# A change to a kernel

A Trainium2 kernel in raw Bass. Each change is traced through the code before it is run; then its result is given, and at the end why.

## The inputs

From the reference program:

~~~python
D_MODEL = 1024
BATCH = 1
SEQ = 1024
DEPTH = 1
S5_WIDTH = 512
S5_GROUP = 16
S5_GROUPS = S5_WIDTH // S5_GROUP
S5_STATE = 64
SGU_WIDTH = 512
SGU_HEADS = 4
SGU_HEAD_DIM = SGU_WIDTH // SGU_HEADS
SGU_CHUNK = 128
N_GROUPS = 4
EXPERTS_PER_GROUP = 8
N_EXPERTS = N_GROUPS * EXPERTS_PER_GROUP
TOP_K = 2
D_EXPERT = 512
MOE_BLOCK = 128
PLE_DIM = 256
IN_COLS = S5_WIDTH + 2 * SGU_WIDTH + 2 * D_MODEL
EPS = 1e-6
kernel_name = "hybrid_s5_sgu_hiermoe_ple"
~~~

The reference program's inputs, by name, type and shape:

~~~text
x: float32 [1, 1024, 1024]
p: float32 [1, 1, 1024, 256]
norm_mix: float32 [1, 1024]
w_in: float32 [1, 1024, 3584]
s5_a_re: float32 [1, 32, 64]
s5_a_im: float32 [1, 32, 64]
s5_log_dt: float32 [1, 32]
s5_b_re: float32 [1, 32, 64, 16]
s5_b_im: float32 [1, 32, 64, 16]
s5_c_re: float32 [1, 32, 16, 64]
s5_c_im: float32 [1, 32, 16, 64]
s5_d: float32 [1, 512]
w_glu: float32 [1, 512, 2048]
sgu_norm: float32 [1, 512]
sgu_w: float32 [1, 4, 128, 128]
sgu_b: float32 [1, 4, 128]
w_sgu_proj: float32 [1, 512, 1024]
w_out: float32 [1, 1024, 1024]
norm_ffn: float32 [1, 1024]
w_router_group: float32 [1, 1024, 4]
b_router_group: float32 [1, 4]
w_router_expert: float32 [1, 1024, 32]
b_router_expert: float32 [1, 32]
w_expert_gate: float32 [1, 32, 1024, 512]
w_expert_up: float32 [1, 32, 1024, 512]
w_expert_down: float32 [1, 32, 512, 1024]
norm_ple: float32 [1, 1024]
w_ple_gate: float32 [1, 1024, 1024]
w_ple_proj: float32 [1, 256, 1024]
norm_final: float32 [1024]
~~~

## The kernel

This version passes the check below. Parts that the changes do not touch are left out, as marked.

~~~python
import math
from contextlib import ExitStack
import concourse.bass as bass
from concourse import mybir
from concourse.alu_op_type import AluOpType as ALU
F32, F32R, I32, U32 = mybir.dt.float32, mybir.dt.float32r, mybir.dt.int32, mybir.dt.uint32
ACT = mybir.ActivationFunctionType
AX = mybir.AxisListType
P = 128
D = 1024
KD = D // P
SEQ = 1024
# ... lines 13 to 16 left out
FT = S5W // P
# ... lines 18 to 31 left out
class Counted:
    def __init__(self, eng, sem):
        self.eng, self.sem, self.base, self.n = eng, sem, 0, 0
# ... lines 35 to 37 left out
    def settle(self):
        self.eng.wait_ge(self.sem, self.base + self.n)
# ... lines 40 to 59 left out
def tile_pair_loop(eng, first, second, counted=None, per=0):
    first(0, 0)
    with eng.Fori(0, NT // 2 - 1) as i:
# ... lines 63 to 73 left out
def complex_product(eng, step, out_re, out_im, a_re, a_im, b_re, b_im, tmp0, tmp1):
    step.did(eng.tensor_tensor(tmp0, a_re, b_re, ALU.mult))
    step.did(eng.tensor_tensor(tmp1, a_im, b_im, ALU.mult))
    step.settle()
    step.did(eng.tensor_tensor(out_re, tmp0, tmp1, ALU.subtract))
    step.settle()
    step.did(eng.tensor_tensor(tmp0, a_re, b_im, ALU.mult))
    step.did(eng.tensor_tensor(tmp1, a_im, b_re, ALU.mult))
    step.settle()
    step.did(eng.tensor_tensor(out_im, tmp0, tmp1, ALU.add))
    step.settle()
def unit_length(eng, step, c, s, tmp0, tmp1):
    step.did(eng.tensor_tensor(tmp0, c, c, ALU.mult))
    step.did(eng.tensor_tensor(tmp1, s, s, ALU.mult))
    step.settle()
    step.did(eng.tensor_tensor(tmp0, tmp0, tmp1, ALU.add))
    step.settle()
    step.did(eng.tensor_scalar(tmp0, tmp0, -0.5, 1.5, ALU.mult, ALU.add))
    step.settle()
    step.did(eng.tensor_tensor(c, c, tmp0, ALU.mult))
    step.did(eng.tensor_tensor(s, s, tmp0, ALU.mult))
    step.settle()
def exponential(vec, step, out, x, t0, t1, t2, whole):
    def op(ins):
        step.did(ins)
        step.settle()
    op(vec.tensor_scalar(t0, x, -87.0, 88.0, ALU.max, ALU.min))
    op(vec.tensor_scalar(t1, t0, 1.0 / math.log(2.0), MAGIC, ALU.mult, ALU.add))
    op(vec.tensor_scalar(t1, t1, MAGIC, None, ALU.subtract))
    op(vec.scalar_tensor_tensor(t0, t1, -LN2HI, t0, ALU.mult, ALU.add))
    op(vec.scalar_tensor_tensor(t0, t1, -LN2LO, t0, ALU.mult, ALU.add))
    op(vec.tensor_scalar(t2, t0, 1.0 / math.factorial(7), None, ALU.mult))
    for k in range(6, 0, -1):
        op(vec.scalar_tensor_tensor(t2, t2, 1.0 / math.factorial(k), t0, ALU.add, ALU.mult))
    op(vec.tensor_scalar(t2, t2, 1.0, None, ALU.add))
    op(vec.tensor_scalar(whole, t1, 127.0, None, ALU.add))
    op(vec.tensor_scalar(whole, whole, 23, None, ALU.logical_shift_left))
    op(vec.tensor_tensor(out, t2, whole.bitcast(F32), ALU.mult))
def setup_block(nc, m, ins, dr):
    at, sem = m.at, m.sem
    xn_hi = at("xn_hi", [P, KD, SEQ], 0, F32R)
    xn_lo = at("xn_lo", [P, KD, SEQ], 32, F32R)
    e_re = at("e_re", [P, PAIRS, P], 64)
    e_im = at("e_im", [P, PAIRS, P], 72)
    o_re = at("o_re", [P, PAIRS, 9, GC], 80)
    o_im = at("o_im", [P, PAIRS, 9, GC], 89)
    w_re = at("w_re", [P, PAIRS, P], 98)
    w_im = at("w_im", [P, PAIRS, P], 106)
    ident = at("ident", [P, P], 207.25)
    mag8 = at("mag8", [P, PAIRS], 196.5)
    kpad = at("kpad", [GC, GROUPS, 15 * GC], 114)
    x = at("x_rows", [P, NT, D], 146)
    t9a = at("t9a", [P, PAIRS * 9 * GC], 178)
    t9b = at("t9b", [P, PAIRS * 9 * GC], 187)
    par = at("par", [P, P], 196.75)
    ldt = at("ldt", [P, 2], 197.25)
    par_t = at("par_t", [P, 96], 197.5)
    small = at("small", [P, 24, PAIRS], 198)
    whole = at("whole", [P, PAIRS], 199.5, I32)
    pw_re = at("pw_re", [P, PAIRS, 9], 200)
    pw_im = at("pw_im", [P, PAIRS, 9], 200.75)
    b_re = at("b_re", [P, PAIRS, GC], 201.5)
    b_im = at("b_im", [P, PAIRS, GC], 202.5)
    bb_re = at("bb_re", [P, PAIRS, GC], 203.5)
    bb_im = at("bb_im", [P, PAIRS, GC], 204.5)
    c_re = at("c_re", [P, PAIRS, GC], 205.5)
    ssq = at("ssq", [P, NT], 206.75)
    rstd = at("rstd", [P, NT], 206.875)
    gmix = at("gmix", [P, KD], 207)
    c_im = at("c_im", [P, PAIRS, GC], 144)
    zk = at("zk", [P, 4, PAIRS], 145)
    craw = at("craw", [P, 2, FT, 2, NS], 114)
    wt0 = at("wt0", [P, PAIRS, 64], 146)
    wt1 = at("wt1", [P, PAIRS, 64], 150)
    TILES = FT + 1
    columns = [f * P for f in range(FT)] + [2 * S5W]
    p_raw = at("a_p_raw", [P, TILES, KD, P], 122)
    p_hi, p_lo = at("a_p_hi", [P, 2, KD, P], 154, F32R), at("a_p_lo", [P, 2, KD, P], 162, F32R)
    p_out = at("a_p_out", [P, 2, SEQ], 170)
    s_const, s_par, s_b, s_c, s_x, s_g = (sem(f"a_{n}") for n in ("const", "par", "b", "c", "x", "g"))
    v_step, g_step, a_step = sem("a_v_step"), sem("a_g_step"), sem("a_a_step")
    s_cleared, s_par_in, s_par_t = sem("a_cleared"), sem("a_par_in"), sem("a_par_t")
    s_ct, s_phase, s_sin, s_ang = sem("a_ct"), sem("a_phase"), sem("a_sin"), sem("a_ang")
    s_e_made, s_et, s_et_copied = sem("a_e_made"), sem("a_et"), sem("a_et_copied")
    s_k_ready, s_k, s_k_copied, s_kd = sem("a_k_ready"), sem("a_k"), sem("a_k_copied"), sem("a_kd")
    s_sq, s_inv, s_xs, s_xt, s_hi, s_lo = (sem(f"a_{n}") for n in ("sq", "inv", "xs", "xt", "hi", "lo"))
# ... lines 160 to 165 stand in the diff
        block = local.enter_context(nc.Block())
        @block.sync
        def _(sp):
            xv = ins["x"][0].rearrange("(c p) d -> p c d", p=NT)
            for p in range(NT):
                sp.dma_start(x[:, p, :], xv[p]).then_inc(s_x, 16)
            sp.wait_ge(s_sq, 1)
            w_v = ins["w_in"][0].rearrange("(k p) c -> p k c", p=P)
            for f, col in enumerate(columns):
                sp.dma_start(p_raw[:, f, :, :], w_v[:, :, col:col + P]).then_inc(s_p_raw, 16)
            sp.wait_ge(s_powers, 1)
            for s in range(2):
                col = 2 * S5W + (s + 1) * P
                sp.dma_start(next_raw[:, s, :, :], w_v[:, :, col:col + P]).then_inc(s_next_raw[s], 16)
            sp.wait_ge(s_k_copied, GROUPS // 4)
            sp.dma_start(dr["kpad"], kpad[:, :, :]).then_inc(s_kd, 16)
            sp.wait_ge(s_kd, 16)
        @block.gpsimd
        def _(gp):
            step = Counted(gp, g_step)
            gp.memset(par[:, :], 0.0).then_inc(s_cleared, 1)
            step.did(gp.memset(ident[:, :], 0.0))
            step.settle()
            gp.affine_select(out=ident[:, :], in_=ident[:, :], compare_op=ALU.not_equal, fill=1.0, base=0,
                             pattern=[[-1, P]], channel_multiplier=1).then_inc(s_const, 1)
# ... lines 191 to 198 stand in the diff
                shape = [P, PAIRS, n]
                complex_product(gp, step, w_re[:, :, n:2 * n], w_im[:, :, n:2 * n],
                                w_re[:, :, 0:n], w_im[:, :, 0:n],
                                bc(zr.unsqueeze(2), shape), bc(zi.unsqueeze(2), shape),
                                wt0[:, :, 0:n], wt1[:, :, 0:n])
                if 2 * n < P:
# ... lines 205 to 210 stand in the diff
        @block.scalar
        def _(act):
            step = Counted(act, a_step)
            act.wait_ge(s_cleared, 1)
            pair_rows = lambda a: a[0].rearrange("(q h) n -> q (h n)", h=2)
            act.dma_start(par[0:16, :], pair_rows(ins["s5_a_re"])).then_inc(s_par, 16)
            act.dma_start(par[32:48, :], pair_rows(ins["s5_a_im"])).then_inc(s_par, 16)
            act.dma_start(ldt[64:80, :], ins["s5_log_dt"][0].rearrange("(q h) -> q h", h=2)).then_inc(s_par, 16)
            for i, name in enumerate(("s5_c_re", "s5_c_im")):
                for h in range(2):
                    act.dma_start(craw[:, i, :, h, :],
                                  ins[name][0].rearrange("(f g) c n -> (g c) f n", f=FT)).then_inc(s_c, 16)
            with nc.allow_non_contiguous_dma(reason="short vectors, channels across partitions"):
                act.dma_start(gmix[:, :], ins["norm_mix"][0].rearrange("(k p) -> p k", p=P)).then_inc(s_g, 16)
            act.dma_start(b_re[:, :, :], ins["s5_b_re"][0].rearrange("(q h) n c -> (h n) q c", h=2)).then_inc(s_b, 16)
            act.dma_start(b_im[:, :, :], ins["s5_b_im"][0].rearrange("(q h) n c -> (h n) q c", h=2)).then_inc(s_b, 16)
            for p in range(NT):
                if p == 0:
                    act.wait_ge(s_x, 16 * NT)
                step.did(act.activation(t9a[:, 0:D], x[:, p, :], ACT.Square, accum_out=ssq[:, p:p + 1]))
                step.settle()
            act.nop().then_inc(s_sq, 1)
            act.wait_ge(s_inv, 1)
            step.did(act.activation(rstd[:, :], rstd[:, :], ACT.Sqrt))
            step.settle()
            for p in range(NT):
                act.activation(x[:, p, :], x[:, p, :], ACT.Copy, scale=rstd[:, p:p + 1]).then_inc(s_xs, 1)
            act.wait_ge(s_g, 16)
            for n in range(2 * KD):
                k, half = n // 2, n % 2
                act.wait_ge(s_xt, n + 1)
                act.activation(xn_hi[:, k, half * HALF:(half + 1) * HALF], ps[:, n % 4, :], ACT.Copy,
                               scale=gmix[:, k:k + 1]).then_inc(s_hi, 1)
            act.wait_ge(s_ang, 1)
            step.did(act.activation(small[:, 2, :], small[:, 0, :], ACT.Sin))
            step.did(act.activation(small[:, 3, :], small[:, 1, :], ACT.Sin))
            step.settle()
            act.nop().then_inc(s_sin, 1)
            def weights_high(f):
                if f >= 2:
                    act.wait_ge(s_p_mm, 2 * f - 2)
                act.activation(p_hi[:, f % 2, :, :], p_raw[:, f, :, :], ACT.Copy).then_inc(s_p_hi, 1)
            act.wait_ge(s_xt, 2 * KD)
            act.wait_ge(s_p_raw, 16 * TILES)
            weights_high(0)
            weights_high(1)
            for f in range(TILES):
                if f >= 2:
                    act.wait_ge(s_p_out[f % 2], 16 * (f // 2))
                for half in range(2):
                    act.wait_ge(s_p_mm, 2 * f + half + 1)
                    act.activation(p_out[:, f % 2, half * HALF:(half + 1) * HALF], ps[:, P_BANK[f % 2] + half, :],
                                   ACT.Copy).then_inc(s_p_ev, 1)
                if f + 2 < TILES:
                    weights_high(f + 2)
                act.wait_ge(s_p_ev, 2 * f + 2)
                act.dma_start(dr["proj"][f * P:(f + 1) * P, :], p_out[:, f % 2, :]).then_inc(s_p_out[f % 2], 16)
            for s in range(2):
                act.wait_ge(s_p_out[s], 16 * ((TILES + 1 - s) // 2))
        @block.vector
        def _(vec):
            step = Counted(vec, v_step)
            def op(instruction):
                step.did(instruction)
                step.settle()
            tt, ts, stt = vec.tensor_tensor, vec.tensor_scalar, vec.scalar_tensor_tensor
            s = lambda i: small[:, i, :]
            vec.wait_ge(s_par, 48)
            op(vec.tensor_copy(par[64:80, :].rearrange("q (h n) -> q h n", h=2),
                               bc(ldt[64:80, :].unsqueeze(2), [16, 2, NS])))
            vec.nop().then_inc(s_par_in, 1)
            vec.wait_ge(s_par_t, 1)
            op(vec.tensor_copy(par_t[:, :], ps[:, 7, 0:96]))
            are, aim, ldt_t = par_t[:, 0:16], par_t[:, 32:48], par_t[:, 64:80]
            dt, mag, ang = s(4), s(5), s(6)
            exponential(vec, step, dt, ldt_t, s(10), s(11), s(12), whole[:, :])
            op(tt(s(13), are, dt, ALU.mult))
            exponential(vec, step, mag, s(13), s(10), s(11), s(12), whole[:, :])
            op(tt(ang, aim, dt, ALU.mult))
            op(ts(s(10), ang, 1.0 / (2.0 * math.pi), MAGIC, ALU.mult, ALU.add))
            op(ts(s(10), s(10), MAGIC, None, ALU.subtract))
            op(stt(s(0), s(10), -PI2A, ang, ALU.mult, ALU.add))
            op(stt(s(0), s(10), -PI2B, s(0), ALU.mult, ALU.add))
            op(stt(s(0), s(10), -PI2C, s(0), ALU.mult, ALU.add))
            op(ts(s(0), s(0), 3.1415925, -3.1415925, ALU.min, ALU.max))
            op(ts(s(1), s(0), 0.5, None, ALU.mult))
            vec.nop().then_inc(s_ang, 1)
            vec.wait_ge(s_sq, 1)
            op(ts(rstd[:, :], ssq[:, :], 1.0 / D, EPS, ALU.mult, ALU.add))
            vec.reciprocal(rstd[:, :], rstd[:, :]).then_inc(s_inv, 1)
            vec.wait_ge(s_ct, 1)
            for i, c in enumerate((c_re, c_im)):
                for h in range(2):
                    src = ps[64 * h:64 * h + 64, 5 + i, :].rearrange("n (q h c) -> n q h c", h=2, c=GC)[:, :, h, :]
                    op(vec.tensor_copy(c[64 * h:64 * h + 64, :, :], src))
            for n in range(2 * KD):
                k, half = n // 2, n % 2
                col = slice(half * HALF, (half + 1) * HALF)
# ... lines 309 to 319 stand in the diff
            op(ts(cs, s(10), -2.0, 1.0, ALU.mult, ALU.add))
            unit_length(vec, step, cs, sn, s(10), s(11))
            op(vec.memset(pw_re[:, :, 0:1], 1.0))
            op(vec.memset(pw_im[:, :, 0:1], 0.0))
            lb_re, lb_im = pw_re[:, :, 1], pw_im[:, :, 1]
            op(tt(lb_re, mag, cs, ALU.mult))
            op(tt(lb_im, mag, sn, ALU.mult))
            src_r, src_i = cs, sn
            for i, (dst_r, dst_i) in enumerate(((s(14), s(15)), (s(16), s(17)), (zk[:, 0, :], zk[:, 1, :]))):
                complex_product(vec, step, dst_r, dst_i, src_r, src_i, src_r, src_i, s(10), s(11))
                src_r, src_i = dst_r, dst_i
# ... lines 331 to 337 stand in the diff
                                pw_re[:, :, 1:n + 1], pw_im[:, :, 1:n + 1],
# ... lines 339 to 345 stand in the diff
            op(tt(s(10), s(10), s(11), ALU.add))
            op(vec.reciprocal(s(9), s(10)))
            op(tt(s(10), s(8), are, ALU.mult))
            op(tt(s(11), lb_im, aim, ALU.mult))
            op(tt(s(10), s(10), s(11), ALU.add))
            op(tt(s(18), s(10), s(9), ALU.mult))
            op(tt(s(10), lb_im, are, ALU.mult))
# ... lines 353 to 365 stand in the diff
                pr, pi = bc(pw_re[:, q, :].unsqueeze(3), shape), bc(pw_im[:, q, :].unsqueeze(3), shape)
                cr, ci = bc(c_re[:, q, :].unsqueeze(2), shape), bc(c_im[:, q, :].unsqueeze(2), shape)
                view = lambda t: t[:, 0:PAIRS // 2 * 9 * GC].rearrange("p (q k c) -> p q k c", k=9, c=GC)
                complex_product(vec, step, o_re[:, q, :, :], o_im[:, q, :, :], pr, pi, cr, ci, view(t9a), view(t9b))
                op(ts(o_im[:, q, :, :], o_im[:, q, :, :], -1.0, None, ALU.mult))
                vec.nop().then_inc(s_k_ready, 1)
            shape = [P, PAIRS, NT, GC]
            pr, pi = (bc(w[:, :, 0:NT].unsqueeze(3), shape) for w in (pw_re, pw_im))
            br, bi = bc(bb_re[:, :, :].unsqueeze(2), shape), bc(bb_im[:, :, :].unsqueeze(2), shape)
            view = lambda t: t[:, 0:PAIRS * P].rearrange("p (q k c) -> p q k c", k=NT, c=GC)
            e4 = lambda t: t[:, :, :].rearrange("p q (k c) -> p q k c", c=GC)
            complex_product(vec, step, e4(e_re), e4(e_im), pr, pi, br, bi, view(t9a), view(t9b))
            vec.nop().then_inc(s_e_made, 1)
            op(vec.memset(kpad[:, :, 0:7 * GC], 0.0))
            kpad_v = kpad[:, :, :].rearrange("c (q h) w -> c q h w", h=2)
            for n in range(GROUPS // 4):
                a, h = n // 2, n % 2
                vec.wait_ge(s_k, n + 1)
                vec.tensor_copy(kpad_v[:, 4 * a:4 * a + 4, h, 7 * GC:],
                                ps[0:GC, 4 + n % 2, :].rearrange("c (g w) -> c g w", g=4)).then_inc(s_k_copied, 1)
            for n in range(2 * PAIRS // 4):
                vec.wait_ge(s_et, n + 1)
                e = (e_re, e_im)[n // (PAIRS // 4)]
                q = n % (PAIRS // 4) * 4
                vec.tensor_copy(e[:, q:q + 4, :], ps[:, n % 2, :].rearrange("p (q c) -> p q c", q=4)).then_inc(s_et_copied, 1)
        @block.tensor
        def _(pe):
            pe.wait_ge(s_const, 1)
            pe.wait_ge(s_par_in, 1)
            pe.transpose(ps[:, 7, 0:96], par[0:96, :], ident[0:96, 0:96]).then_inc(s_par_t, 1)
            pe.wait_ge(s_c, 64)
            for i in range(2):
                for f in range(FT):
                    last = pe.transpose(ps[:, 5 + i, f * P:(f + 1) * P],
                                        craw[:, i, f, :, :].rearrange("p h n -> p (h n)"), ident[:, :])
            last.then_inc(s_ct, 1)
            pe.wait_ge(s_xs, NT)
            for n in range(2 * KD):
                k, half = n // 2, n % 2
                if n >= 4:
                    pe.wait_ge(s_lo, n - 3)
                for j in range(4):
                    last = pe.transpose(ps[:, n % 4, j * P:(j + 1) * P],
                                        x[:, half * 4 + j, k * P:(k + 1) * P], ident[:, :])
                last.then_inc(s_xt, 1)
            pe.wait_ge(s_lo, 2 * KD)
            def project(f):
                pe.wait_ge(s_p_lo, f + 1)
                for half in range(2):
                    col = slice(half * HALF, (half + 1) * HALF)
                    if f >= 2:
                        pe.wait_ge(s_p_ev, 2 * f + half - 3)
                    bank = ps[:, P_BANK[f % 2] + half, :]
                    for k in range(KD):
                        pe.matmul(bank, p_hi[:, f % 2, k, :], xn_hi[:, k, col], start=k == 0, stop=False)
                        pe.matmul(bank, p_hi[:, f % 2, k, :], xn_lo[:, k, col], start=False, stop=False)
                        last = pe.matmul(bank, p_lo[:, f % 2, k, :], xn_hi[:, k, col], start=False, stop=k == KD - 1)
                    last.then_inc(s_p_mm, 1)
            project(0)
            project(1)
            project(2)
            project(3)
            project(4)
            for n in range(GROUPS // 4):
                h = n % 2
                pe.wait_ge(s_k_ready, 1 if n < GROUPS // 8 else 2)
                if n >= 2:
                    pe.wait_ge(s_k_copied, n - 1)
                for j in range(4):
                    q, rows = n // 2 * 4 + j, slice(64 * h, 64 * h + 64)
                    dst = ps[0:GC, 4 + n % 2, j * P:(j + 1) * P]
                    taps = [o[rows, q, 0:NT, :].rearrange("p k c -> p (k c)") for o in (o_re, o_im)]
                    pe.matmul(dst, bb_re[rows, q, :], taps[0], start=True, stop=False)
                    last = pe.matmul(dst, bb_im[rows, q, :], taps[1], start=False, stop=True)
                last.then_inc(s_k, 1)
            pe.wait_ge(s_e_made, 1)
            for n in range(2 * PAIRS // 4):
                e = (e_re, e_im)[n // (PAIRS // 4)]
                if n >= 2:
                    pe.wait_ge(s_et_copied, n - 1)
                for j in range(4):
                    last = pe.transpose(ps[:, n % 2, j * P:(j + 1) * P], e[:, n % (PAIRS // 4) * 4 + j, :], ident[:, :])
                last.then_inc(s_et, 1)
    return dict(xn_hi=xn_hi, xn_lo=xn_lo, e_re=e_re, e_im=e_im, o_re=o_re, o_im=o_im, w_re=w_re, w_im=w_im,
                ident=ident, mag8=mag8, next_raw=next_raw, s_next_raw=s_next_raw)
def project_block(nc, m, ins, dr, t):
    at, sem = m.at, m.sem
    xn_hi, xn_lo, w_re, w_im, mag8 = t["xn_hi"], t["xn_lo"], t["w_re"], t["w_im"], t["mag8"]
    e_re, e_im, o_re, o_im = t["e_re"], t["e_im"], t["o_re"], t["o_im"]
    toep = at("toep", [P, GROUPS, P], 64)
    u = at("s5_in", [P, GROUPS, P], 114)
    h_re = at("h_re", [P, PAIRS, P], 130)
    h_im = at("h_im", [P, PAIRS, P], 138)
    raw, s_raw = t["next_raw"], t["s_next_raw"]
    w_hi = at("p_w_hi", [P, 2, KD, P], 154, F32R)
    w_lo = at("p_w_lo", [P, 2, KD, P], 162, F32R)
# ... lines 462 to 476 left out
    with ExitStack() as local:
# ... lines 478 to 500 left out
        def _(gp):
            for i in range(TURNS):
                for s in range(2):
                    gp.wait_ge(s_hi, i * 2 + (s + 1))
                    gp.tensor_tensor(w_lo[:, s, :, :], raw[:, s, :, :], w_hi[:, s, :, :].bitcast(F32),
                                     ALU.subtract).then_inc(s_split, 1)
# ... lines 507 to 522 left out
                for half in range(2):
                    act.wait_ge(s_acc, i * 4 + (2 * s + half + 1))
                    target = u_first if 2 * i + s == FT - 1 else out[:, s, :]
                    act.activation(target[:, half * HALF:(half + 1) * HALF], ps[:, 2 * s + half, :],
                                   ACT.Copy).then_inc(s_acc_free, 1)
                if 2 * i + s == FT - 1:
                    return
                act.wait_ge(s_acc_free, i * 4 + (4 + 2 * s + 2))
                rows = S5W + (i * 2 + s + 1) * P
                act.dma_start(dr["proj"][rows:rows + P, :], out[:, s, :]).then_inc(s_stored[s], 16)
            high(0, 0, first=True)
            high(0, 1, first=True)
            for i in range(TURNS - 1):
                for s in range(2):
                    evacuate(i, s)
                    high(i + 1, s)
            for s in range(2):
                evacuate(TURNS - 1, s)
        @block.vector
        def _(vec):
            step = Counted(vec, v_step)
            step.did(vec.memset(h_re[:, :, 0:1], 0.0))
            step.did(vec.memset(h_im[:, :, 0:1], 0.0))
            t0, t1, f_re, f_im = (tmp[:, i, :, :] for i in range(4))
            def product(out, a, b, c, d, op, x, y):
                step.did(vec.tensor_tensor(x, a, b, ALU.mult))
                step.did(vec.tensor_tensor(y, c, d, ALU.mult))
                step.settle()
                step.did(vec.tensor_tensor(out, x, y, op))
                step.settle()
            for a in range(PAIRS // 4):
                wr, wi = quad(w_re, a), quad(w_im, a)
                er, ei = (ps[:, 4 + 2 * (a % 2) + i, :].rearrange("p (q k) -> p q k", q=4) for i in range(2))
                vec.wait_ge(s_e, a + 1)
                product(f_re, er, wr, ei, wi, ALU.add, t0, t1)
                product(f_im, ei, wr, er, wi, ALU.subtract, t0, t1)
                vec.nop().then_inc(s_e_read, 1)
                for g, f in ((t0, f_re), (t1, f_im)):
                    for j in range(4):
                        decay = bc(mag8[:, 4 * a + j:4 * a + j + 1], [P, P])
                        step.did(vec.tensor_tensor_scan(g[:, j, :], decay, f[:, j, :], 0.0, ALU.mult, ALU.add))
                step.settle()
                cut, late = slice(0, P - 1), slice(1, P)
                g_re, g_im, wr, wi = t0[:, :, cut], t1[:, :, cut], wr[:, :, cut], wi[:, :, cut]
                x, y = f_re[:, :, cut], f_im[:, :, cut]
                product(quad(h_re, a)[:, :, late], g_re, wr, g_im, wi, ALU.subtract, x, y)
                product(quad(h_im, a)[:, :, late], g_re, wi, g_im, wr, ALU.add, x, y)
                vec.nop().then_inc(s_h, 1)
            u_v = u[:, :, :].rearrange("p (q h) k -> p q h k", h=2)
            for n in range(GROUPS // 4):
                vec.wait_ge(s_y, n + 1)
                vec.tensor_copy(u_v[:, n // 2 * 4:n // 2 * 4 + 4, n % 2, :],
                                ps[:, 4 + n % 4, :].rearrange("p (q k) -> p q k", q=4)).then_inc(s_y_out, 1)
        @block.tensor
        def _(pe):
            pe.nop().then_inc(s_acc_free, 4)
            def tile(i, s):
                pe.wait_ge(s_split, i * 2 + (s + 1))
                for half in range(2):
                    col = slice(half * HALF, (half + 1) * HALF)
                    pe.wait_ge(s_acc_free, i * 4 + (2 * s + half + 1))
                    bank = ps[:, 2 * s + half, :]
                    for k in range(KD):
                        pe.matmul(bank, w_hi[:, s, k, :], xn_hi[:, k, col], start=k == 0, stop=False)
                        pe.matmul(bank, w_hi[:, s, k, :], xn_lo[:, k, col], start=False, stop=False)
                        last = pe.matmul(bank, w_lo[:, s, k, :], xn_hi[:, k, col], start=False, stop=k == KD - 1)
                    last.then_inc(s_acc, 1)
            def state_inputs(a):
                if a >= 2:
                    pe.wait_ge(s_e_read, a - 1)
                for i, e in enumerate((e_re, e_im)):
                    for j in range(4):
                        for h in range(2):
                            q, rows = 4 * a + j, slice(64 * h, 64 * h + 64)
                            last = pe.matmul(ps[rows, 4 + 2 * (a % 2) + i, j * P:(j + 1) * P], e[:, q, rows],
                                             u[:, 2 * q + h, :], start=True, stop=True)
                last.then_inc(s_e, 1)
            tile(0, 0)
            pe.wait_ge(s_u, 16 * NT)
            state_inputs(0)
            state_inputs(1)
            tile(0, 1)
            state_inputs(2)
            tile(1, 0)
            state_inputs(3)
            tile(1, 1)
            pe.wait_ge(s_toep, 16 * NT)
            pe.wait_ge(s_h, PAIRS // 4)
            for n in range(GROUPS // 4):
                h = n % 2
                rows = slice(64 * h, 64 * h + 64)
                if n >= 4:
                    pe.wait_ge(s_y_out, n - 3)
                for j in range(4):
                    q = n // 2 * 4 + j
                    bank = ps[:, 4 + n % 4, j * P:(j + 1) * P]
                    pe.matmul(bank, toep[:, 2 * q + h, :], u[:, 2 * q + h, :], start=True, stop=False)
                    for o, hs in ((o_re, h_re), (o_im, h_im)):
                        last = pe.matmul(bank, o[rows, q, 1:9, :].rearrange("p k c -> p (k c)"), hs[rows, q, :],
                                         start=False, stop=hs is h_im)
                last.then_inc(s_y, 1)
    return dict(v=v, u_first=u_first, bn=bn, nw=nw, dskip=dskip, s_v=s_v, s_small=s_small)
def gating_block(nc, m, ins, dr, t):
    at, sem = m.at, m.sem
    ident = t["ident"]
    y_hi, y_lo = at("y_hi", [P, FT, SEQ], 64, F32R), at("y_lo", [P, FT, SEQ], 80, F32R)
    us_hi, us_lo = at("us_hi", [P, FT, SEQ], 96, F32R), at("us_lo", [P, FT, SEQ], 112, F32R)
    v, bn, nw, dskip, s_v, s_small = (t[n] for n in ("v", "bn", "nw", "dskip", "s_v", "s_small"))
    u = at("u_cm", [P, HEADS, SEQ], 128)
    yc, xs = at("y_conv", [P, FT, SEQ], 80), at("x_s5", [P, FT, SEQ], 64)
    v_tm = at("v_tm", [P, NT, HEADS, P], 162)
    wn, wp, ws_t = at("ws_rows", [P, HEADS, P], 144), at("ws_perm", [P, HEADS, P], 178), at("ws_t", [P, HEADS, P], 180)
    vst, vh = at("v_slice", [P, 2, HEADS, P], 182), at("v_norm", [P, 2, HEADS, P], 186)
    bp = at("b_perm", [P, HEADS, P], 192)
    xn_hi, xn_lo = t["xn_hi"], t["xn_lo"]
    u_raw = at("u_raw", [P, FT, KD, P], 96)
    FIRST = 2
    uw_hi, uw_lo = at("u_w_hi", [P, 2, KD, P], 112, F32R), at("u_w_lo", [P, 2, KD, P], 120, F32R)
    U_BANK = 6
    s_u_hi, s_u_lo, s_u_mm = sem("c_u_hi"), sem("c_u_lo"), sem("c_u_mm")
    tmp = at("c_tmp", [P, 4, HEADS * P], 197)
    ssq = at("c_ssq", [P, NT, HEADS], 205.25)
    rstd = at("c_rstd", [P, NT, HEADS], 205.5)
    s_u = [sem(f"c_u{f}") for f in range(FT)]
    s_w, s_yc, s_masked, s_wp, s_wt, s_t, s_g, s_y_hi, s_y, s_gu, s_vst, s_vt, s_sq, s_v_done, \
        s_inv, s_rstd, s_vh, s_mix, s_us, v_step, g_step = (sem(f"c_{n}") for n in (
            "w", "yc", "masked", "wp", "wt", "t", "g", "y_hi", "y", "gu", "vst", "vt", "sq",
            "v_done", "inv", "rstd", "vh", "mix", "us", "v_step", "g_step"))
    Y_POOL = 2
    chunk = lambda cm, k: cm[:, :, :].rearrange("c h (p j) -> c h p j", p=NT)[:, :, :, bass.ds(k * SC, SC)]
    phased = lambda ap: ap.rearrange("c h (p j) -> c h p j", p=NT)
    permuted = lambda ap: ap.rearrange("a h (c p) -> a h p c", p=NT)
    with ExitStack() as local:
        ps = local.enter_context(nc.psum_tensor("c_ps", [P, 8, HALF], F32))
        block = local.enter_context(nc.Block())
        @block.sync
        def _(sp):
            rows = lambda ap: ap.rearrange("(f p) s -> p f s", p=P)
            sp.dma_start(wn[:, :, :], ins["sgu_w"][0].rearrange("h t s -> t h s")).then_inc(s_w, 16)
            for f in range(1, FT):
                sp.dma_start(u_raw[:, f, :, :], ins["w_in"][0].rearrange("(k p) c -> p k c", p=P)
                             [:, :, S5W + f * P:S5W + (f + 1) * P]).then_inc(s_u[f], 16)
            sp.dma_start(yc[:, :, :], rows(dr["y"])).then_inc(s_yc, 16)
            sp.dma_start(xs[:, :, :], rows(dr["proj"][0:S5W, :])).then_inc(s_yc, 16)
        @block.gpsimd
        def _(gp):
            gp.wait_ge(s_w, 16)
            gp.affine_select(out=wn[:, :, :], in_=wn[:, :, :], compare_op=ALU.is_ge, fill=0.0, base=0,
                             pattern=[[0, HEADS], [-1, P]], channel_multiplier=1).then_inc(s_masked, 1)
            for f in range(1, FT):
                gp.wait_ge(s_u_hi, f)
                gp.tensor_tensor(uw_lo[:, f % 2, :, :], u_raw[:, f, :, :], uw_hi[:, f % 2, :, :].bitcast(F32),
                                 ALU.subtract).then_inc(s_u_lo, 1)
            step = Counted(gp, g_step)
            gp.wait_ge(s_small, 48)
            gp.wait_ge(s_gu, FIRST)
            gp.wait_ge(s_rstd, 1)
            with gp.Fori(0, NT // 2) as i:
                step.loop_body(i, 2)
                for s in range(2):
                    k = i * 2 + s
                    gp.wait_ge(s_mix, i * 2 + (s + 1))
                    step.did(gp.tensor_tensor(vh[:, s, :, :], v_tm[:, k, :, :],
                                              bc(rstd[:, k, :].unsqueeze(2), [P, HEADS, P]), ALU.mult))
                    step.settle()
                    gp.tensor_tensor(vh[:, s, :, :], vh[:, s, :, :], nw[:, :, :], ALU.mult).then_inc(s_vh, 1)
            step.loop_end(NT // 2)
            for f in range(Y_POOL):
                gp.wait_ge(s_y_hi, f + 1)
                gp.tensor_tensor(y_lo[:, f, :], yc[:, f, :], y_hi[:, f, :].bitcast(F32), ALU.subtract).then_inc(s_y, 1)
# ... lines 693 to 731 left out
        def _(vec):
# ... lines 733 to 755 left out
            with vec.Fori(0, NT // 2) as i:
                step.loop_body(i, 2 * 3)
                for s in range(2):
# ... lines 759 to 768 left out
                    vec.tensor_tensor(chunk(us_lo, k), phased(full), chunk(us_hi, k).bitcast(F32),
                                      ALU.subtract).then_inc(s_us, 1)
            step.loop_end(NT // 2)
            for f in range(Y_POOL, FT):
                vec.wait_ge(s_y_hi, f + 1)
                vec.tensor_tensor(y_lo[:, f, :], yc[:, f, :], y_hi[:, f, :].bitcast(F32), ALU.subtract).then_inc(s_y, 1)
# ... lines 775 to 817 left out
def merge_block(nc, m, ins, dr, t):
# ... lines 819 to 846 left out
    with ExitStack() as local:
# ... lines 848 to 883 left out
        def _(gp):
            gp.memset(zero[:, :], 0.0).then_inc(s_zero, 1)
            with gp.Fori(0, KD) as i:
                for r, j in enumerate(ORDER):
                    sl = slice(START[j], START[j] + DEPTH[j])
                    gp.wait_ge(s_hi, i * 5 + (r + 1))
                    gp.tensor_tensor(w_lo[:, sl, :], raw[:, sl, :], w_hi[:, sl, :].bitcast(F32),
                                     ALU.subtract).then_inc(s_split, 1)
            for k in range(WO_POOL):
                gp.wait_ge(s_wo_hi, k + 1)
                gp.tensor_tensor(wo_lo[:, k, :], wo_raw[:, k, :], wo_hi[:, k, :].bitcast(F32), ALU.subtract).then_inc(s_wo_lo, 1)
# ... lines 895 to 924 left out
        def _(vec):
# ... lines 926 to 950 left out
            for k in range(WO_POOL, KD):
                vec.wait_ge(s_wo_hi, k + 1)
                vec.tensor_tensor(wo_lo[:, k, :], wo_raw[:, k, :], wo_hi[:, k, :].bitcast(F32), ALU.subtract).then_inc(s_wo_lo, 1)
# ... lines 954 to 982 left out
def mixer_out_block(nc, m, ins, dr, t):
# ... lines 984 to 997 left out
    s_x, s_par, s_mg_hi, s_mg_split, s_mm, s_h, s_inv, s_rstd, s_xt, s_xtt, s_ev, s_rt, \
# ... lines 999 to 1003 left out
    with ExitStack() as local:
# ... lines 1005 to 1007 left out
        def _(sp):
# ... lines 1009 to 1013 left out
            def store(n, s):
                sp.wait_ge(s_xt, n + 1)
# ... lines 1016 to 1037 left out
        def _(gp):
            gp.nop().then_inc(s_mg_split, 2)
            with gp.Fori(0, NT // 2) as i:
                for s in range(2):
                    gp.wait_ge(s_mg_hi, i * 2 + (s + 1))
                    gp.tensor_tensor(mg_lo[:, s, :, :], mg[:, s, :, :], mg_hi[:, s, :, :].bitcast(F32),
                                     ALU.subtract).then_inc(s_mg_split, 1)
# ... lines 1045 to 1075 left out
        def _(vec):
# ... lines 1077 to 1081 left out
            def residual_and_norm(n, s):
# ... lines 1083 to 1096 left out
                vec.scalar_tensor_tensor(xt[:, s, :], row, rstd[:, one], g[:, :], ALU.mult, ALU.mult).then_inc(s_xt, 1)
# ... lines 1098 to 1103 left out
        def _(pe):
# ... lines 1105 to 1119 left out
            def transposes(n, s):
                pe.wait_ge(s_xt, n + 1)
# ... lines 1122 to 1150 left out
def routing_block(nc, m, ins, dr, t):
# ... lines 1152 to 1172 left out
    both, before, pos = (new(n, [P, NT, EXPERTS]) for n in ("both", "before", "pos"))
# ... lines 1174 to 1183 left out
    with ExitStack() as local:
# ... lines 1185 to 1210 left out
        def _(vec):
# ... lines 1212 to 1227 left out
            tt(g4a[:, :, :], gl, wide(a[:, :], NGRP), ALU.subtract).then_inc(s_e1, 1)
# ... lines 1229 to 1243 left out
            tt(c[:, :], gsum[:, :], a[:, :], ALU.subtract).then_inc(s_e2, 1)
# ... lines 1245 to 1264 left out
            op(tt(start[:, :], incl[:, :], extra[:, :], ALU.subtract))
# ... lines 1266 to 1277 left out
            op(tt(blk[:, :], blk[:, :], ek[:, :], ALU.subtract))
# ... lines 1279 to 1309 left out
def expert_block(nc, m, ins, dr, t):
# ... lines 1311 to 1325 left out
    (s_gu_hi, s_gu_lo, s_gu_used, s_dn_hi, s_dn_lo, s_dn_used, s_xg, s_xt, s_xt_hi, s_xt_lo, s_sig, s_t,
# ... lines 1327 to 1332 left out
    def load(eng, j, expert):
# ... lines 1334 to 1337 left out
        eng.dma_start(raw[:, j, :].rearrange("p (k f) -> p k f", k=w),
                      src[bass.ds(expert, 1), :, n, :].rearrange("o p k f -> (o p) k f")).then_inc(s_raw[j], 16)
    def load_gate_up(eng, e, expert):
        for j in range(4):
            eng.wait_ge(s_gu_lo, e * 8 + (-4 if j < 2 else 0))
            load(eng, j, expert)
    def load_down(eng, e, expert):
        for j in (4, 5):
            eng.wait_ge(s_dn_lo, e * 4 + (2 if j == 4 else 4))
            load(eng, j, expert)
    def store(eng, e):
        eng.wait_ge(s_y, e + 2)
        eng.dma_start(dr["yr"][bass.ds(e * BLK, BLK), :], y[:, :]).then_inc(s_y_out, 16)
    def overflow(eng, body):
        n_over = eng.value_load(over_n[0:1, 0:1], min_val=0, max_val=OVER)
        with eng.Fori(0, OVER) as b:
            with eng.If(n_over > b):
                body(b)
    with ExitStack() as local:
# ... lines 1357 to 1375 left out
        def _(gp):
            def gather(e):
                gp.wait_ge(s_xt, e + 1)
# ... lines 1379 to 1389 left out
        def _(act):
# ... lines 1391 to 1404 left out
            def x_high(e):
                act.wait_ge(s_xt, e + 2)
# ... lines 1407 to 1455 left out
        def _(vec):
            vec.nop().then_inc(s_dn_lo, 4)
            vec.nop().then_inc(s_hid, 1)
            def gu_low(e, k):
                vec.wait_ge(s_gu_hi, e * 8 + (k + 1))
                vec.tensor_tensor(gu_lo[:, k % GU, :, :], gate_up(k), gu_hi[:, k % GU, :, :].bitcast(F32),
                                  ALU.subtract).then_inc(s_gu_lo, 1)
            def dn_low(e, k):
                vec.wait_ge(s_dn_hi, e * 4 + (k + 1))
                vec.tensor_tensor(dn_lo[:, k, :, :], down(k), dn_hi[:, k, :, :].bitcast(F32), ALU.subtract).then_inc(s_dn_lo, 1)
# ... lines 1466 to 1470 left out
            def x_low(e):
                vec.wait_ge(s_xt_hi, e + 1)
                vec.tensor_tensor(xt_lo[:, :, :].rearrange("p (b k) c -> p b (k c)", b=2), ps[:, XT:XT + 2, :],
                                  xt_hi[:, :, :].rearrange("p (b k) c -> p b (k c)", b=2).bitcast(F32),
                                  ALU.subtract).then_inc(s_xt_lo, 1)
            def h_low(e):
                vec.wait_ge(s_ht_hi, e + 1)
                vec.tensor_tensor(ht_lo[:, :, :].rearrange("p k c -> p (k c)"), ps[:, HT, :],
                                  ht_hi[:, :, :].rearrange("p k c -> p (k c)").bitcast(F32), ALU.subtract).then_inc(s_ht_lo, 1)
# ... lines 1480 to 1511 left out
        def _(pe):
            pe.nop().then_inc(s_gu_used, 4)
            pe.nop().then_inc(s_dn_used, 4)
            pe.nop().then_inc(s_xt, 1)
            pe.nop().then_inc(s_y, 1)
            def x_transposes(e):
# ... lines 1518 to 1520 left out
                last.then_inc(s_xt, 1)
# ... lines 1522 to 1571 left out
def output_block(nc, m, ins, dr, t, out):
# ... lines 1573 to 1586 left out
    pt_hi, pt_lo = at("p_hi", [P, 2, KP, P], 178, F32R), at("p_lo", [P, 2, KP, P], 180, F32R)
# ... lines 1588 to 1596 left out
    (s_par, s_raw, s_whi, s_wsplit, s_y1, s_y2, s_h1, s_inv, s_rstd, s_xn, s_xt, s_x_hi, s_x_lo, s_mm,
# ... lines 1598 to 1600 left out
    with ExitStack() as local:
# ... lines 1602 to 1628 left out
        def _(gp):
            def split():
                for k in ON_POOL:
                    gp.wait_ge(s_whi, k + 1)
                    gp.tensor_tensor(w_lo[k], raw[k], w_hi[k].bitcast(F32), ALU.subtract).then_inc(s_wsplit, 1)
# ... lines 1634 to 1642 left out
        def _(act):
# ... lines 1644 to 1652 left out
            def norm(n, s):
# ... lines 1654 to 1657 left out
                act.wait_ge(s_xt, n + 1)
# ... lines 1659 to 1674 left out
        def _(vec):
# ... lines 1676 to 1679 left out
            def split(slices):
                for k in slices:
                    if k not in ON_POOL:
                        vec.wait_ge(s_whi, k + 1)
                        vec.tensor_tensor(w_lo[k], raw[k], w_hi[k].bitcast(F32), ALU.subtract).then_inc(s_wsplit, 1)
# ... lines 1685 to 1692 left out
            def combine(n, s):
# ... lines 1694 to 1707 left out
                step.did(vec.tensor_tensor(xt_lo[:, s, :, :].rearrange("p (b k) c -> p b (k c)", b=2), ps[:, XT:XT + 2, :],
                                  xt_hi[:, s, :, :].rearrange("p (b k) c -> p b (k c)", b=2).bitcast(F32), ALU.subtract))
                step.settle()
                vec.tensor_tensor(pt_lo[:, s, :, :], ps[:, PT, 0:KP * P].rearrange("p (k c) -> p k c", k=KP),
                                  pt_hi[:, s, :, :].bitcast(F32), ALU.subtract).then_inc(s_x_lo, 1)
# ... lines 1713 to 1728 left out
        def _(pe):
            pe.nop().then_inc(s_mm, 4)
            def transposes(n, s):
# ... lines 1732 to 1738 left out
                last.then_inc(s_xt, 1)
# ... lines 1740 to 1792 left out
~~~

## The check

Each version is built for the chip and then run in the instruction-level simulator with its race detector on. The run must end, and the outputs must be finite and agree with the reference within bounds. A version can fail by a data race, a semaphore race, a deadlock, NaN or inf, wrong values, a read of memory that it has not written, or a refusal by the build. The simulator fills memory that was never written with NaN and refuses most reads of bytes that still belong to an earlier tile.

## Change 1, to the kernel above

~~~diff
--- before.py
+++ after.py
@@ -160,6 +160,10 @@
     s_p_raw, s_p_hi, s_p_lo, s_p_mm, s_p_ev = (sem(f"a_p_{n}") for n in ("raw", "hi", "lo", "mm", "ev"))
     s_p_out = [sem(f"a_p_out{s}") for s in range(2)]
     next_raw, s_next_raw, s_powers = at("p_raw", [P, 2, KD, P], 146), [sem(f"b_raw{s}") for s in range(2)], sem("a_powers")
+    def weights_low(eng, f):
+        eng.wait_ge(s_p_hi, f + 1)
+        eng.tensor_tensor(p_lo[:, f % 2, :, :], p_raw[:, f, :, :], p_hi[:, f % 2, :, :].bitcast(F32),
+                          ALU.subtract).then_inc(s_p_lo, 1)
     P_BANK = (2, 6)
     with ExitStack() as local:
         ps = local.enter_context(nc.psum_tensor("a_ps", [P, 8, HALF], F32))
@@ -191,8 +195,10 @@
             step.did(gp.memset(w_re[:, :, 0:1], 1.0))
             step.did(gp.memset(w_im[:, :, 0:1], 0.0))
             step.settle()
+            gp.wait_ge(s_xt, 2 * KD)
+            gp.wait_ge(s_p_lo, 1)
+            weights_low(gp, 1)
             gp.wait_ge(s_phase, 1)
-            gp.wait_ge(s_xt, 2 * KD)
             zr, zi, z2r, z2i = zk[:, 0, :], zk[:, 1, :], zk[:, 2, :], zk[:, 3, :]
             n = 1
             while n < P:
@@ -205,6 +211,8 @@
                     complex_product(gp, step, z2r, z2i, zr, zi, zr, zi, wt0[:, :, 0], wt1[:, :, 0])
                     unit_length(gp, step, z2r, z2i, wt0[:, :, 0], wt1[:, :, 0])
                     zr, zi, z2r, z2i = z2r, z2i, zr, zi
+                if n in (4, 16, 32):
+                    weights_low(gp, {4: 2, 16: 3, 32: 4}[n])
                 n *= 2
             step.settle()
             gp.nop().then_inc(s_powers, 1)
@@ -309,11 +317,8 @@
                 vec.wait_ge(s_hi, n + 1)
                 stt(xn_lo[:, k, col], ps[:, n % 4, :], gmix[:, k:k + 1], xn_hi[:, k, col].bitcast(F32),
                     ALU.mult, ALU.subtract).then_inc(s_lo, 1)
-            def weights_low(f):
-                vec.wait_ge(s_p_hi, f + 1)
-                tt(p_lo[:, f % 2, :, :], p_raw[:, f, :, :], p_hi[:, f % 2, :, :].bitcast(F32), ALU.subtract).then_inc(s_p_lo, 1)
             vec.wait_ge(s_xt, 2 * KD)
-            weights_low(0)
+            weights_low(vec, 0)
             vec.wait_ge(s_sin, 1)
             cs, sn = s(7), s(2)
             op(tt(s(10), s(3), s(3), ALU.mult))
@@ -331,7 +336,6 @@
                 op(tt(mag8[:, :], mag if i == 0 else mag8[:, :], mag if i == 0 else mag8[:, :], ALU.mult))
             unit_length(vec, step, src_r, src_i, s(10), s(11))
             vec.nop().then_inc(s_phase, 1)
-            weights_low(1)
             for n in (1, 2, 4):
                 shape = [P, PAIRS, n]
                 complex_product(vec, step, pw_re[:, :, n + 1:2 * n + 1], pw_im[:, :, n + 1:2 * n + 1],
@@ -339,7 +343,6 @@
                                 bc(pw_re[:, :, n:n + 1], shape), bc(pw_im[:, :, n:n + 1], shape),
                                 t9a[:, 0:PAIRS * n].rearrange("p (q n) -> p q n", n=n),
                                 t9b[:, 0:PAIRS * n].rearrange("p (q n) -> p q n", n=n))
-            weights_low(2)
             op(ts(s(8), lb_re, -1.0, None, ALU.add))
             op(tt(s(10), are, are, ALU.mult))
             op(tt(s(11), aim, aim, ALU.mult))
@@ -353,13 +356,11 @@
             op(tt(s(11), s(8), aim, ALU.mult))
             op(tt(s(10), s(10), s(11), ALU.subtract))
             op(tt(s(19), s(10), s(9), ALU.mult))
-            weights_low(3)
             vec.wait_ge(s_b, 32)
             shape = [P, PAIRS, GC]
             view = lambda t: t[:, 0:PAIRS * GC].rearrange("p (q c) -> p q c", c=GC)
             complex_product(vec, step, bb_re[:, :, :], bb_im[:, :, :], b_re[:, :, :], b_im[:, :, :],
                             bc(s(18).unsqueeze(2), shape), bc(s(19).unsqueeze(2), shape), view(t9a), view(t9b))
-            weights_low(4)
             shape = [P, PAIRS // 2, 9, GC]
             for part in range(2):
                 q = slice(part * PAIRS // 2, (part + 1) * PAIRS // 2)
~~~

### Trace

1. The hunks, in order.
 - Hunk 1 adds a shared `weights_low(eng, f)`: waits on `s_p_hi`, reads `p_raw[f]` and `p_hi[f % 2]`, writes `p_lo[f % 2]`, increments `s_p_lo`.
 - Hunk 2 (gpsimd) moves `gp.wait_ge(s_xt, 2 * KD)` ahead of the `s_phase` wait and adds `gp.wait_ge(s_p_lo, 1)` and `weights_low(gp, 1)`.
 - Hunk 3 (gpsimd) adds `weights_low(gp, {4: 2, 16: 3, 32: 4}[n])` in the doubling loop.
 - Hunk 4 (vector) removes the local helper and keeps slice 0 as `weights_low(vec, 0)`.
 - Hunks 5, 6 and 7 (vector) remove `weights_low(1)`, `(2)`, `(3)` and `(4)`, and with them the vector waits `s_p_hi >= 2, 3, 4, 5`.
 - No PSUM bank or allocation changes.

2. Is the new gpsimd instruction legal? `p_raw`, `p_hi` and `p_lo` all come from `at(...)` at 122, 154 and 162 in SBUF. The inputs are F32 and an F32R bitcast to F32, and the output is F32R. `project_block` issues the same form on `gp` with `w_lo`. No operand is in PSUM, which GPSIMD cannot touch. The operands are legal.

3. Is `weights_low(gp, 1)` early for the bytes of `p_lo`? `x` is `[P, 8, 1024]` F32, 32 KiB at 146, so it covers 146 to 178 and `p_lo` (162 to 170) lies over it. PE reads `x` in the transposes that give `s_xt`, and `gp.wait_ge(s_xt, 2 * KD)` = 16 now stands before the call. That also still precedes `wt0`/`wt1` at 146 and 150. The old `x` data are finished with, so this closes.

4. Can two engines' increments of `s_p_lo` be confused? Vector gives the first (slice 0). Gpsimd passes `gp.wait_ge(s_p_lo, 1)` before it gives the second. PE waits `s_p_lo >= f + 1`: 1 can be met only by vector, and 2 to 5 by gpsimd's slices 1, 2, 3 and 4. Between those slices, `complex_product` settles on `g_step`, and the `s_p_hi` waits chain back through PE. For f = 3, `s_p_hi >= 4` needs act's `s_p_mm >= 4`, so `project(1)` has consumed count 2. No count is ambiguous.

5. Do the slots of `p_lo` get overwritten while PE reads them? Slice 2 writes slot 0. It waits `s_p_hi >= 3`, and act's `weights_high(2)` waits `s_p_mm >= 2`, both halves of `project(0)`. Slice 3 writes slot 1 after `s_p_mm >= 4`; slice 4 writes slot 0 after `s_p_mm >= 6`. Each slot is free when written.

6. Is there a cycle? The loop has n = 1, 2, 4, 8, 16, 32, 64, so 4, 16 and 32 are each met once.
 - Slice 1 needs `s_p_hi >= 2`; act gives both starting copies after `s_xt` and `s_p_raw`, and vector has already supplied `s_ang` before `s_xt` is waited for there.
 - Slice 2 at n = 4 needs `project(0)`, which needs vector's slice 0 only.
 - Slice 3 at n = 16 needs `project(1)`, which needs slice 1, done earlier on gpsimd.
 - Slice 4 at n = 32 needs `project(2)`, which needs slice 2.
 - `s_phase` comes from vector after `weights_low(vec, 0)` and `s_sin`, neither of which needs gpsimd's slices.
 The evacuations wait on `s_p_mm` and on `s_p_out` from act's own stores. No cycle appears. `s_powers` now comes after slice 4, and on SP this delays the `next_raw` loads and can delay the `kpad` store behind them.

7. What else did the removed vector waits protect? Vector later executes `op(vec.memset(kpad[:, :, 0:7 * GC], 0.0))`. `kpad` is `[GC, GROUPS, 15 * GC]` at 114. With 16 channels and 32 groups, a row is 240 * 4 = 960 bytes and the tensor is 32 * 960 = 30720 bytes, so it spans 114 to 144 on partitions 0 to 15. `p_raw` is `[P, 5, 8, 128]` at 122: 20480 bytes, 122 to 142. It lies wholly within `kpad`'s range.
 In bytes from 114 KiB, slice f of `p_raw` starts at 8192 + 4096 f. The memset writes 448 bytes from 960 g:
 - g = 13 writes 12480 to 12928, in slice 1 (12288 to 16384);
 - g = 18 writes 17280 to 17728, in slice 2 (16384 to 20480);
 - g = 22 writes 21120 to 21568, in slice 3 (20480 to 24576);
 - g = 26 writes 24960 to 25408, in slice 4 (24576 to 28672).
 The bytes shared are real, not just the envelopes.

8. Before the change, who ordered them? Vector's `weights_low(4)` waited `s_p_hi >= 5`, so every act read of `p_raw` in `weights_high` had finished. The low-part reads of slices 1 to 4 were vector's own, earlier in its strict FIFO queue, with many `settle` waits between them and the memset.

9. After the change, is there any other route to the memset? The vector waits from slice 0 onward are `s_p_hi >= 1`, `s_sin >= 1`, `s_b >= 32` and the `v_step` settles.
 - `s_sin` is given by act before `weights_high(0)`, so it covers no `p_raw` read.
 - `s_b` counts two loads.
 - `v_step` counts vector alone.
 - `s_k_ready` and `s_e_made` are increments by vector, not waits.
 - `vec.wait_ge(s_k, n + 1)` would carry order, since PE's first `s_k` follows `project(4)`, which waited `s_p_lo >= 5`. It stands after the memset, so it protects only the `kpad_v` copies.
 Hunks 4 to 7 cover this whole stretch of vector, so no hidden line supplies a wait.

10. Does the reverse order exist, with the readers after the memset by some semaphore? Gpsimd waits on `s_phase`, given long before the memset, and on `s_p_hi`. Act waits on `s_p_mm`, `s_p_out`, `s_p_ev` and `s_p_raw`. None follows the memset. Thus gpsimd's reads of `p_raw` slices 2 to 4 (and slice 1), and act's `weights_high(1)` to `(4)` reads, are unordered with vector's write. The Trainium skill's architecture page states that engines run in parallel with their own streams and synchronise only through semaphores. Nothing closes this.

11. Are DMA writes into `p_raw` also exposed? Act waits `s_p_raw >= 80` before `weights_high(0)`, and vector waits `s_p_hi >= 1`, so the loads have landed before the memset. That pair is ordered. `craw` at 114 to 118 is read by PE before `s_ct`, which vector waits for, so that closes too.

12. Weighing. Lost ordering between vector's `kpad` memset and both gpsimd's and act's reads of `p_raw` is a missing dependency on every schedule. If the memset does overtake a read, weight rows on partitions 0 to 15 turn to zero and the values go wrong as well, but the unordered pair comes before any comparison. Semaphore counts, slots, legality and progress all hold. The forecast is a data race on 122 to 142, reported at the memset or at a late reader of `p_raw`.

Verdict before the run: it fails with a data race (chance of passing: 4 in 100).

### Result

The version failed with a data race.

~~~text
RaceCondition: Single-core race (core 0)
WRITE(kpad_59) without proper synchronization with prior op READ(a_p_raw_83) which is Pool instruction #11, but this WRITE is only synchronized with Pool instructions through #8.
Prior Instruction I-125 :  PL TensorTensor wait:S[a_p_hi]>=2 out=[dt.float32r@a_p_lo_85_set+1024:[[2048, 128], [1, 1024]]] in=[dt.float32@a_p_raw_83_set+1024:[[5120, 128], [1, 1024]], dt.float32@a_p_hi_84_set+1024:[[2048, 128], [1, 1024]]] op=AluOpType.subtract  update:S[a_p_lo]++1
Current Instruction I-764 : DVE Memset out=[dt.float32@kpad_59_set:[[7680, 16], [240, 32], [1, 112]]] mode=Const constant=0  update:S[a_v_step]++1
~~~

## Trying a fix

Step 10 found this: Pool #11, I-125, is `weights_low(gp, 1)` reading `a_p_raw_83`; DVE I-764, the `kpad_59` memset, waits for Pool only through #8. `vec.wait_ge(s_p_lo, TILES)` directly before it covers every gpsimd slice and, through their `s_p_hi` waits, act's reads.

~~~diff
--- before.py
+++ after.py
@@ -378,4 +378,5 @@
             complex_product(vec, step, e4(e_re), e4(e_im), pr, pi, br, bi, view(t9a), view(t9b))
             vec.nop().then_inc(s_e_made, 1)
+            vec.wait_ge(s_p_lo, TILES)
             op(vec.memset(kpad[:, :, 0:7 * GC], 0.0))
             kpad_v = kpad[:, :, :].rearrange("c (q h) w -> c q h w", h=2)
~~~

`TILES` is 5: vector increments `s_p_lo` once and gpsimd four times, so the wait needs all low parts. Slice 4 depends on `s_phase`, `project(2)` and act's evacuations, all independent of vector work after the memset, so no cycle arises. Act's reads come before the matching `s_p_hi` counts. The remaining risk is a second fault hidden behind this one, perhaps in gpsimd's slot reuse, but the printed waits cover it. Chance of passing: 93 in 100.

The patched version passed the check.

The patched version passed the whole check, so the detector finds the reads ordered before the memset; it was not run on a chip. The patch cures the fault and keeps the move to gpsimd. It gives up only the overlap of the memset with slices still unsplit. The memset could instead stand after the first `vec.wait_ge(s_k, n + 1)`, which follows `project(4)`; no run tested that.

## Why change 1 failed

The deciding rule, from the Trainium skill's architecture page, is that engines run in parallel and synchronise only through semaphores. Before the change, vector's queue with its `settle` waits protected the low-part reads, and the wait in `weights_low(4)` protected act's. A chip could therefore lose weights on partitions 0 to 15. Whether its timing ever allows that is not run.

The trace in hindsight. The forecast was right. Steps 7 to 10 decided it: byte overlap, the old wait of vector on act's last copy, and no remaining route to the memset.

Step 9 says "Hunks 4 to 7 cover this whole stretch of vector". They do not: the `lb_re` products and the `o_re`/`e_re` section stand only in the kernel listing. The printed lines in the gaps add no such wait, so its conclusion holds.

Step 12 says "weight rows on partitions 0 to 15 turn to zero". Only 448 of each 960 bytes are written.

The failing run confirms the Pool pair for slice 1. By the printed waits, slices 2 to 4 and act's reads of slices 1 to 4 were unordered too, but the message does not name them. The wait in the patched version covers them all; no run tested them apart.

To carry over. When work moves from one engine's queue to another, list every later access that the old queue or a removed wait put after that work or after a third engine's work. This includes a write that reuses bytes read earlier, and a read or write of bytes written earlier. Check that each such pair on shared bytes is still ordered, by a semaphore wait, by a chain of waits or, within one engine, by waits such as `settle` or an explicit drain.
